# A change to a kernel

A Trainium2 kernel in Tile for eight cores. Each change is traced through the code before it is run; then its result is given, and at the end why.

## The inputs

From the reference program:

~~~python
D_MODEL = 1024
BATCH = 1
SEQ = 512
DEPTH = 1
N_MEM = 256
A_HEADS = 8
A_HEAD_DIM = 64
A_WIDTH = A_HEADS * A_HEAD_DIM
IDX_HEADS = 8
IDX_DIM = 64
TOPK_MAX = 256
Q_BLOCK = 128
CONV_WIDTH = 512
CONV_K = 3
X_HEADS = 4
X_HEAD_DIM = D_MODEL // X_HEADS
D_FF = 2816
ROPE_THETA = 10000.0
EPS = 1e-6
SPLITS = (A_WIDTH, A_HEAD_DIM, A_HEAD_DIM, IDX_HEADS * IDX_DIM, IDX_DIM, IDX_HEADS,
          CONV_WIDTH, CONV_WIDTH, CONV_WIDTH, D_MODEL, D_MODEL)
IN_WIDTH = (A_WIDTH + 2 * A_HEAD_DIM + IDX_HEADS * IDX_DIM + IDX_DIM + IDX_HEADS
            + 3 * CONV_WIDTH + 2 * D_MODEL)
kernel_name = "hybrid_dsa_shortconv_gated_block"
_drawn_inputs = setup_float32
def setup_float32(seed: int = 0) -> dict:
    key = jax.random.key(0)
    ks = iter(jax.random.split(key, 32))
    def w(shape, fan_in):
        return jax.random.normal(next(ks), (DEPTH,) + shape, jnp.float32) * fan_in ** -0.5
    def gain(n):
        return 1.0 + 0.05 * jax.random.normal(next(ks), (DEPTH, n), jnp.float32)
    x = jax.random.normal(next(ks), (BATCH, SEQ, D_MODEL), jnp.float32)
    mem = jax.random.normal(next(ks), (BATCH, N_MEM, D_MODEL), jnp.float32)
    return {
        "x": x,
        "mem": mem,
        "ffn1_pre_g": gain(D_MODEL),
        "ffn1_post_g": gain(D_MODEL),
        "ffn1_w1": w((D_MODEL, D_FF), D_MODEL),
        "ffn1_w3": w((D_MODEL, D_FF), D_MODEL),
        "ffn1_w2": w((D_FF, D_MODEL), D_FF),
        "mix_pre_g": gain(D_MODEL),
        "mix_post_g": gain(D_MODEL),
        "w_in": w((D_MODEL, IN_WIDTH), D_MODEL),
        "conv_w": w((CONV_K, CONV_WIDTH), CONV_K),
        "w_a_out": w((A_WIDTH, D_MODEL), A_WIDTH),
        "w_b_out": w((CONV_WIDTH, D_MODEL), CONV_WIDTH),
        "w_out": w((D_MODEL, D_MODEL), D_MODEL),
        "mem_g": gain(D_MODEL),
        "xattn_pre_g": gain(D_MODEL),
        "xattn_post_g": gain(D_MODEL),
        "xattn_w_q": w((D_MODEL, D_MODEL), D_MODEL),
        "xattn_w_kv": w((D_MODEL, 2 * D_MODEL), D_MODEL),
        "xattn_w_o": w((D_MODEL, D_MODEL), D_MODEL),
        "ffn2_pre_g": gain(D_MODEL),
        "ffn2_post_g": gain(D_MODEL),
        "ffn2_w1": w((D_MODEL, D_FF), D_MODEL),
        "ffn2_w3": w((D_MODEL, D_FF), D_MODEL),
        "ffn2_w2": w((D_FF, D_MODEL), D_FF),
    }
def setup_float32(seed=0):
    import zlib
    import numpy as np
    out = dict(_drawn_inputs(seed))
    spreads = {}
    factors = {'ffn2_pre_g': 3.087, 'ffn2_post_g': 4.123}
    for name, (base, spread) in spreads.items():
        noise = np.random.default_rng([zlib.crc32(name.encode()), seed]).standard_normal(out[name].shape)
        drawn = base * np.exp(spread * noise) if base else spread * noise
        out[name] = __import__('jax').numpy.asarray(drawn.astype(out[name].dtype))
    for name, factor in factors.items():
        out[name] = (out[name] * factor).astype(out[name].dtype)
    return out
def setup_inputs():
    return {k: jnp.asarray(v).astype(jnp.bfloat16) for k, v in setup_float32(0).items()}
~~~

## The kernel

This version passes the check below. Parts that the changes do not touch are left out, as marked.

~~~python
import numpy as np
import ml_dtypes
from concourse import mybir
import concourse.bass as bass
BF = mybir.dt.bfloat16
F32 = mybir.dt.float32
A = mybir.AluOpType
ACTF = mybir.ActivationFunctionType
AX = mybir.AxisListType
P = 128
T = 512
D = 1024
TOK = 64
# ... lines 14 to 20 stand in the diff
        "x": (None, m, None),
        "ffn1_w1": (None, None, m),
        "ffn1_w3": (None, None, m),
        "ffn1_w2": (None, m, None),
# ... lines 25 to 28 left out
def _tables():
    p = np.arange(P)
    ident = np.eye(P, dtype=np.float32)
    dup = (p[:, None] % 64 == p[None, :] % 64).astype(np.float32)
# ... lines 33 to 49 left out
def kernel(tc, ins, outs):
    nc = tc.nc
    V, S, G, PE = nc.vector, nc.scalar, nc.gpsimd, nc.tensor
# ... lines 53 to 56 left out
    groups = [list(range(8))]
    pid = nc.sync.partition_id()
    with tc.sbuf_pool(name="keep", bufs=1) as kp, tc.sbuf_pool(name="work", bufs=2) as wp, tc.psum_pool(name="ps", bufs=7) as pp, tc.psum_pool(name="pw", bufs=1) as pwp, tc.manual_schedule():
        def ps(name):
            t = pp.tile([P, 512], F32, tag="ps", name=name)
            return t
        def load(out, in_):
            nc.sync.dma_start(out=out, in_=in_)
        def pieces(w, src, rows, cols, gates=()):
            n = -(-cols // 712)
            c = -(-cols // n)
            for k in range(rows):
                for row, g in gates:
                    if row == k:
                        S.copy(w[0:1, k, 0:1], g)
                for j in range(0, cols, c):
                    load(w[:, k, j:min(j + c, cols)], src[:, k, j:min(j + c, cols)])
        wps = pwp.tile([P, 512], F32, name="wps")
        def warm(n):
            for _ in range(n):
                PE.matmul(wps[:], lhsT=ident, rhs=cb[:], start=True, stop=True)
        def v3(ap):
            return ap.rearrange("p (k t) -> p k t", t=TOK)
        def fl(t):
            return t[:].rearrange("p k t -> p (k t)")
        def bt(r, n=8):
            return r[:].unsqueeze(1).to_broadcast([P, n, TOK])
        def bg(g, n=8):
            return g.unsqueeze(2).to_broadcast([P, n, TOK])
        def small(nm, n=1, dt=F32):
            return wp.tile([P, n], dt, tag=nm, name=nm)
        B0 = kp.tile([P, 4096], BF, name="B0")
        B1 = kp.tile([P, 4096], BF, name="B1")
        B2 = kp.tile([P, 4096], BF, name="B2")
        def halves(b):
            return [b[:, i * 2048:(i + 1) * 2048].rearrange("p (r f) -> p r f", r=8) for i in range(2)]
        def quarters(b):
            return [b[:, i * 1024:(i + 1) * 1024].rearrange("p (r f) -> p r f", r=8) for i in range(4)]
# ... lines 95 to 100 stand in the diff
        gnames = ["mem_g", "ffn1_post_g", "mix_pre_g", "mix_post_g", "xattn_pre_g", "xattn_post_g", "ffn2_pre_g", "ffn2_post_g"]
        xo = kp.tile([TOK, D], BF, name="xo")
        load(xo[:], ins["x"][0])
        cb = kp.tile([P, 512], BF, name="cb")
        load(cb[:], cb_d[:, :])
        ident, dup, swap, ones = (cb[:, i * P:(i + 1) * P] for i in range(4))
        gv1 = kp.tile([8, P], BF, name="gv1")
        load(gv1[:], ins["ffn1_pre_g"][0, :].rearrange("(o p) -> o p", p=P))
# ... lines 109 to 118 left out
        def ffn_w2(n):
            w2 = kp.tile([P, 3, D], BF, tag="w2", name=n + "w2")
            s2 = ins[n + "_w2"][0]
            pieces(w2, s2[0:256, :].rearrange("(o p) f -> p o f", p=P), 2, D)
            for j in range(2):
                load(w2[0:96, 2, j * 512:(j + 1) * 512], s2[256:352, j * 512:(j + 1) * 512])
            return w2
        f1w13 = ffn_w13("ffn1")
        eps_t = kp.tile([P, 2], F32, name="eps_t")
# ... lines 128 to 137 stand in the diff
                inc = cc.remote_dma_broadcast_einops(dst, src, remote_sem=s, repeat="R p f -> S p R f")
                cc.wait_inc(s, inc, acquire=[dst])
            def alltoall(dst, src):
                s = sems.pop(0)
                inc = cc.remote_dma_broadcast_einops(dst, src, remote_sem=s, rearrange="R p S f -> S p R f")
                cc.wait_inc(s, inc, acquire=[dst])
            g1p = ps("g1p")
# ... lines 145 to 149 left out
            rr = kp.tile([P, TOK], F32, name="rr")
# ... lines 151 to 154 left out
            for i in range(2):
                up = ps("up")
                for k in range(4):
                    PE.matmul(up[:, k * TOK:(k + 1) * TOK], lhsT=xo[:, (i * 4 + k) * P:(i * 4 + k + 1) * P], rhs=ident[0:TOK, 0:TOK], start=True, stop=True)
                ups.append(up)
                if i == 0:
                    PE.matmul(g1p[:, 0:8], lhsT=gv1[:, :], rhs=ident[0:8, 0:8], start=True, stop=True)
                    V.tensor_copy(g1T[:], g1p[:, 0:8])
                sl = slice(4 * i, 4 * i + 4)
                V.tensor_tensor(u1[:, sl, :], v3(up[:, 0:256]), bg(g1T[:, sl], 4), A.mult)
                allgather(u1_r[i], u1[:, sl, :].rearrange("p k t -> p (k t)"))
                S.activation(xsq[:, sl, :], v3(up[:, 0:256]), ACTF.Square)
# ... lines 167 to 175 stand in the diff
            for i in range(2):
                V.tensor_copy(xT[:, 4 * i:4 * i + 4, :], v3(ups[i][:, 0:256]))
            R_all = rr_r[:].rearrange("p r f -> p (r f)")
            warm(4)
            for i, n in enumerate(gnames):
                S.dma_start(out=gv[i * 8:(i + 1) * 8, :], in_=ins[n][0, :].rearrange("(o p) -> o p", p=P))
            S.dma_start(out=gv[64:76, :], in_=ins["conv_w"][0].rearrange("k (c p) -> (k c) p", p=P))
            def wload(name, lo, hi, rows=8, tag=None, gates=()):
                w = kp.tile([P, rows, hi - lo], BF, tag=tag or f"{name}_{lo}", name=f"{name}_{lo}")
                pieces(w, ins[name][0][:, lo:hi].rearrange("(o p) f -> p o f", p=P), rows, hi - lo, gates)
                return w
            memt = [kp.tile([P, D], BF, tag=f"mem{i}", name=f"mem{i}") for i in range(2)]
            for i in range(2):
                for j in range(2):
                    load(memt[i][:, j * 512:(j + 1) * 512], ins["mem"][0, i * P:(i + 1) * P, j * 512:(j + 1) * 512])
            f1w2 = ffn_w2("ffn1")
# ... lines 192 to 200 stand in the diff
            msz = (128, 128, 96)
            CH = ((0, 2), (2, 2), (4, 2), (6, 1), (7, 1))
            def ffn_a(rhs, w13, nm, mid=None):
                w1, w3 = w13
# ... lines 205 to 216 left out
                for k, m, wi in order2:
                    mm(k, m, wi)
                    if (k, wi) == (7, 1):
                        sl = wp.tile([P, T], F32, tag="w2k", bufs=4, name=nm + "silu")
                        h = kp.tile([P, T], BF, tag=f"hid{m}", name=f"{nm}hid{m}")
                        n = msz[m]
                        for q in range(2 if m == 2 else 1):
                            cs = slice(q * 256, q * 256 + 256) if m == 2 else slice(0, 512)
                            V.tensor_tensor(sl[0:n, cs], acc[m, 0][0:n, cs], R_all[0:n, cs], A.mult)
                            S.activation(sl[0:n, cs], sl[0:n, cs], ACTF.Silu)
                        for q in range(2 if m == 2 else 1):
# ... lines 228 to 234 stand in the diff
            def rv1(c):
                d0, n = CH[c]
                return B1[:, d0 * 512:(d0 + n) * 512].rearrange("p (r f) -> p r f", r=8)
            def ffn_b(hid, w2, c):
# ... lines 239 to 241 left out
                else:
                    if c == 3:
                        fs3.append(kp.tile([P, 2, 8, 1, TOK], BF, tag="fs3", name="f1fs3"))
# ... lines 245 to 249 left out
                src = [p_[:].rearrange("p (r t) -> p r t", t=TOK) for p_ in po]
# ... lines 251 to 258 left out
            def post_eps(hss, nm):
                E = kp.tile([P, TOK], F32, tag="E", name=nm)
                V.tensor_scalar(E[:], hss[:], EPS / D, EPS * EPS, A.mult, A.add)
                return E
            class Norm:
                def __init__(self, nm, g1, scale, eps, hb, Sx, g2, E=None):
# ... lines 265 to 269 left out
                    if g2:
                        self.tg = kp.tile([P, 8, TOK], BF, tag="tg_", bufs=1, name=nm + "tg")
                        self.st12 = ps(nm + "st12")
                    self.st0 = ps(nm + "st0")
                def chunk(self, c, F):
                    nm, (d0, n) = self.nm, CH[c]
                    sl = slice(d0, d0 + n)
# ... lines 277 to 280 left out
                    if self.g2:
                        pr = wp.tile([P, 2, 2, TOK], BF, tag="pr", bufs=4, name=nm + "pr")
                        V.tensor_tensor(pr[:, 0:n, 0, :], self.tt[:, sl, :], self.hb[:, sl, :], A.mult)
                        V.tensor_tensor(pr[:, 0:n, 1, :], self.tt[:, sl, :], self.tt[:, sl, :], A.mult)
                        G.tensor_tensor(self.tg[:, sl, :], self.tt[:, sl, :], bg(gcol(self.g2)[:, sl], n), A.mult)
                    self.parts.append((sq, pr))
                def stats(self, c):
                    sq, pr = self.parts[c]
                    n, last = CH[c][1], len(CH) - 1
                    for i in range(n):
                        PE.matmul(self.st0[:, 0:TOK], lhsT=ones, rhs=sq[:, i, :], start=(c == 0 and i == 0), stop=(c == last))
                    if self.g2:
# ... lines 293 to 311 stand in the diff
                        V.tensor_tensor(hg[:, sl], self.tg[:, sl], bt(rb, 4), A.mult)
                        V.tensor_tensor(hg[:, sl], hg[:, sl], xg[:, sl], A.add)
                        if ready:
                            ready(i, hg)
                    a = small("na", TOK)
                    V.tensor_tensor(a[:], self.st12[:, TOK:2 * TOK], r[:], A.mult)
                    V.scalar_tensor_tensor(a[:], self.st12[:, 0:TOK], 2.0, a[:], A.mult, A.add)
                    V.tensor_tensor(a[:], a[:], r[:], A.mult)
                    hss = kp.tile([P, TOK], F32, tag="hss", bufs=2, name=nm + "hss")
                    V.tensor_tensor(hss[:], a[:], self.Sx[:], A.add)
# ... lines 322 to 329 stand in the diff
                    m = kp.tile([P, 8, TOK], F32, tag="fs0", name=nm + "m")
                    G.tensor_tensor(m[:], self.tt[:], bt(r), A.mult)
                    h = kp.tile([P, 8, TOK], F32, tag="h", bufs=2, name=nm + "h")
                    G.tensor_tensor(h[:], m[:], hf[:], A.add)
                    return h
            def next_in(h, gname, nm):
                hb = kp.tile([P, 8, TOK], BF, tag="hb", bufs=2, name=nm + "hb")
                G.tensor_copy(hb[:], h[:])
# ... lines 338 to 348 left out
            mss = kp.tile([P, 4], F32, name="mss")
# ... lines 350 to 356 left out
            wk5t = kp.tile([P, 5, NDT, 128], BF, tag="wk5", name="wk5t")
            wk5 = [wk5t[:, i] for i in range(5)]
# ... lines 359 to 378 left out
            def mem_transpose(k2):
                pt = ps("mpt")
                for k in range(2):
                    for i in range(2):
                        PE.matmul(pt[:, k * 256 + i * P:k * 256 + (i + 1) * P], lhsT=memt[i][:, (k2 * 2 + k) * P:(k2 * 2 + k + 1) * P], rhs=mdg[:, i, :], start=True, stop=True)
                mts.append((k2, pt))
            ffn_b(hid, f1w2, 0)
            mem_stats(0)
# ... lines 387 to 397 stand in the diff
            reds = {}
            def fc(c):
                d0, n = CH[c]
                red = ps("red")
                rv = rv1(c)
                for s in range(8):
                    PE.matmul(red[:, 0:n * TOK], lhsT=ident, rhs=rv[:, s, :], start=(s == 0), stop=(s == 7))
                N1.chunk(c, red[:, 0:n * TOK])
            ffn_b(hid, f1w2, 3)
            ffn_b(hid, f1w2, 4)
            wk_run(2)
# ... lines 409 to 416 stand in the diff
            fc(2)
            N1.stats(1)
            warm(1)
            fc(3)
            N1.stats(2)
            warm(1)
            fc(4)
            N1.stats(3)
            N1.stats(4)
            mem_transpose(0)
            mem_transpose(1)
# ... lines 428 to 434 stand in the diff
                    PE.matmul(pt[0:m, c0:c0 + TOK], lhsT=w[:, k, col:col + m], rhs=x[:, k, :], start=(k == 0), stop=(k == NDT - 1))
            kp5 = ps("kp5")
            for j in range(5):
                proj(kp5, j * TOK, wk5[j], 0, P, hg)
            cr = kp.tile([P, TOK], F32, name="cr")
            sr = kp.tile([P, TOK], F32, name="sr")
            V.tensor_tensor(cr[:], core_t[:, 0:64], r2[:], A.mult)
            V.tensor_tensor(sr[:], core_t[:, 64:128], r2[:], A.mult)
# ... lines 443 to 446 left out
            V.tensor_tensor(ka[:], k5[:, 0:2, :], bt(cr, 2), A.mult)
            V.tensor_tensor(kb[:], k5[:, 2:4, :], bt(sr, 2), A.mult)
            V.tensor_tensor(kvx[:, 0:2, :], ka[:], kb[:], A.add)
            V.tensor_tensor(kvx[:, 2, :], k5[:, 4, :], r2[:], A.mult)
# ... lines 451 to 460 stand in the diff
            for t in range(4):
                proj(qp, t * TOK, w_kq, 128 + t * P, P, hg)
            S.copy(qraw[:, 0:4, :], v3(qp[:, 0:256]))
            mem_evac()
            for k in range(0, 8, 4):
                G.tensor_tensor(mT[:, k:k + 4], mT[:, k:k + 4], gcol("mem_g")[:, k:k + 4].unsqueeze(2).to_broadcast([P, 4, 256]), A.mult)
            wip = ps("wip")
            for k in range(NDT):
                PE.matmul(wip[0:TOK, 0:8], lhsT=hg[:, k, :], rhs=w_kq[:, k, 704:712], start=(k == 0), stop=(k == NDT - 1))
            wcol = kp.tile([P, 4], F32, name="wcol")
            for half in range(2):
                V.tensor_copy(wcol[half * 64:(half + 1) * 64, :].rearrange("p (a b) -> p a b", b=2),
                              wip[0:TOK, 0:8].rearrange("p (b h a) -> p h a b", b=2, h=2)[:, half])
# ... lines 474 to 493 stand in the diff
            for j, (b, t0) in enumerate(JS):
                rp = ps("rp")
                PE.matmul(rp[:], lhsT=qT[b:b + 64, t0:t0 + 2, :], rhs=kvx_r[b:b + 64, :, 64:128], start=True, stop=True)
                rps.append(rp)
            warm(1)
            for j in range(4):
                rl = wp.tile([P, T], BF, tag="rl", bufs=3, name="rl")
                if j % 2 == 0:
                    S.activation(rl[:], rps[j][:], ACTF.Relu)
# ... lines 503 to 508 stand in the diff
                    fill.append(lambda k=k: PE.matmul(pt[:, c0:c0 + TOK], lhsT=w[:, k, col:col + P], rhs=x[:, k, :], start=(k == 0), stop=(k == nk - 1)))
# ... lines 510 to 549 stand in the diff
                G.tensor_tensor(hs[:, :, 0:2], hs[:, :, 0:2], hs[:, :, 2:4], A.add)
                G.tensor_tensor(cext[:, :, 0:2], hs[:, :, 0].rearrange("p (a b) -> p a b", b=2), hs[:, :, 1].rearrange("p (a b) -> p a b", b=2), A.add)
                cwv = gT[:, 64:76]
                z = kp.tile([P, 4, TOK], F32, tag="xq", name="z")
                zt = kp.tile([P, 4, TOK], F32, tag="hid0", name="zt")
                def cw(j):
                    return cwv[:, j * 4:(j + 1) * 4].unsqueeze(2).to_broadcast([P, 4, TOK])
                G.tensor_tensor(z[:], cext[:, :, 0:TOK], cw(0), A.mult)
                G.tensor_tensor(zt[:], cext[:, :, 1:TOK + 1], cw(1), A.mult)
                G.tensor_tensor(z[:], z[:], zt[:], A.add)
# ... lines 560 to 623 stand in the diff
            V.max(m8[:], zz[:])
            oh = small("oh", 8)
            thr = small("thr")
            V.tensor_scalar(oh[:], io8[:], cu[:], None, A.is_equal)
            j8 = small("j8", 8)
            V.tensor_tensor_reduce(j8[:], oh[:], m8[:], 1.0, 0.0, A.mult, A.add, thr[:])
            V.tensor_tensor(thr[:], thr[:], lo[:], A.max)
            mb = kp.tile([P, T], BF, name="mb")
            V.tensor_scalar(mb[:], sh[:], thr[:], -1e30, A.is_lt, A.mult)
# ... lines 633 to 641 left out
            for j, (b, t0) in enumerate(JS):
                lp = ps("lp")
                PE.matmul(lp[:], lhsT=qT[b:b + 64, 4 + t0:6 + t0, :], rhs=kvx_r[b:b + 64, :, 0:64], start=True, stop=True)
                lps.append(lp)
            mkp = ps("mkp")
            for k in range(NDT):
                PE.matmul(mkp[:, 0:256], lhsT=wkv[:, 0, k, :], rhs=mT[:, k, :], start=(k == 0), stop=(k == NDT - 1))
            for mt in range(2):
                for k in range(NDT):
                    PE.matmul(mkp[:, 256 + mt * P:256 + (mt + 1) * P], lhsT=mT[:, k, mt * P:(mt + 1) * P], rhs=wkv[:, 1, k, :], start=(k == 0), stop=(k == NDT - 1))
            ybp = ps("ybp")
            for t in range(8):
# ... lines 654 to 660 stand in the diff
                mx = small(f"mx{j}")
                V.tensor_tensor_reduce(ml[:], lps[j][:], mb[:], -0.125, 3e38, A.add, A.min, mx[:])
                pe = wp.tile([P, T], BF, tag="rl", bufs=3, name="pe")
                sm = small(f"sm{j}")
                S.activation(pe[:], ml[:], ACTF.Exp, bias=mx[:], scale=-1.0, accum_out=sm[:])
                pes.append(pe)
                sms.append(sm)
            def norm_t(j):
                V.reciprocal(sms[j][:], sms[j][:])
# ... lines 670 to 692 left out
            tps.append(norm_t(3))
# ... lines 694 to 696 left out
            pv(2)
            pv(3)
            oT = kp.tile([P, 4, TOK], BF, tag="oT", name="oT")
# ... lines 700 to 710 stand in the diff
                yap = ps("yap")
                for t in range(4):
# ... lines 713 to 719 stand in the diff
                    pt = ps(nm)
                    for i in range(n):
                        for k in range(NDT):
                            PE.matmul(pt[:, i * TOK:(i + 1) * TOK], lhsT=w[:, k, (d0 + i) * P:(d0 + i + 1) * P], rhs=rhs[:, k, :], start=(k == 0), stop=(k == NDT - 1))
                    N.chunk(c, pt[:, 0:n * TOK])
                    if c:
                        N.stats(c - 1)
                N.stats(len(CH) - 1)
                warm(nwarm)
# ... lines 729 to 735 stand in the diff
            xqp = [ps(f"xqp{i}") for i in range(2)]
            for k0 in (0, 4):
                for i in range(2):
                    for t in range(4):
                        for k in range(k0, k0 + 4):
                            PE.matmul(xqp[i][:, t * TOK:(t + 1) * TOK], lhsT=w_xq[:, k, (4 * i + t) * P:(4 * i + t + 1) * P], rhs=ug[:, k, :], start=(t == 0 and k == 0), stop=(t == 3 and k == NDT - 1))
            for i in range(2):
                V.tensor_tensor(xq[:, 4 * i:4 * i + 4], v3(xqp[i][:, 0:256]), bt(r4, 4), A.mult)
            xls = []
            for i in range(2):
                xl = ps("xl")
                for hh in range(2):
                    o, h = 64 * hh, 2 * i + hh
                    for e in range(2):
                        PE.matmul(xl[o:o + 64, 0:256], lhsT=xq[:, 2 * h + e, :], rhs=mkv_r[:, 2 * h + e, 0:256], start=(e == 0), stop=(e == 1))
                xls.append(xl)
# ... lines 752 to 765 stand in the diff
                V.tensor_scalar(xdg[:, i, :], ident, xsm[:, i:i + 1], None, A.mult)
                xtp = ps("xtp")
                for mt in range(2):
                    PE.matmul(xtp[:, mt * P:(mt + 1) * P], lhsT=xpe[:, i, mt * P:(mt + 1) * P], rhs=xdg[:, i, :], start=True, stop=True)
                xtps.append(xtp[:, 0:256].rearrange("p (a b) -> p a b", b=P))
            V.tensor_copy(xpT[:, 0:2, :], xtps[0])
            S.copy(xpT[:, 2:4, :], xtps[1])
            xoa = kp.tile([P, 8, TOK], BF, tag="mA", name="xoa")
            for i in range(2):
                xop2 = ps("xop2")
                for r in range(4):
                    for mt in range(2):
                        PE.matmul(xop2[:, r * TOK:(r + 1) * TOK], lhsT=mkv_r[:, 4 * i + r, 256 + mt * P:256 + (mt + 1) * P], rhs=xpT[:, 2 * i + mt, (r // 2) * 64:(r // 2) * 64 + 64], start=(mt == 0), stop=(mt == 1))
                if i == 0:
                    V.tensor_copy(xoa[:, 0:4], v3(xop2[:, 0:256]))
                else:
                    S.copy(xoa[:, 4:8], v3(xop2[:, 0:256]))
            warm(1)
# ... lines 784 to 790 stand in the diff
            E2 = post_eps(hss3, "E2")
            g4 = gcol("ffn2_post_g")
            fin_r = halves(B0)
            H = 32
# ... lines 795 to 799 left out
            def up_b(a, c, mid=None):
# ... lines 801 to 816 left out
                else:
                    for i in range(2):
# ... lines 819 to 822 left out
                        src = po[:].rearrange("p (e r t) -> p r e t", e=2, t=H)
# ... lines 824 to 830 left out
            def red_b(a, c):
# ... lines 832 to 836 left out
                S.activation(sq[:], F, ACTF.Square)
                V.scalar_tensor_tensor(tt4[:, a, 4 * c:4 * c + 4, :], F, 0.5, g4[:, 4 * c:4 * c + 4].unsqueeze(2).to_broadcast([P, 4, H]), A.mult, A.mult)
                parts[a, c] = sq
            def stat_b(a, c):
                if c == 0:
                    sts[a] = ps(f"n4st{a}")
                for i in range(4):
                    PE.matmul(sts[a][:, 0:H], lhsT=ones, rhs=parts[a, c][:, i, :], start=(c == 0 and i == 0), stop=(c == 1 and i == 3))
# ... lines 845 to 852 stand in the diff
            def fin_b(a):
                fp = ps("fp")
                for g in range(4):
                    for i in range(2):
                        PE.matmul(fp[g * H:(g + 1) * H, i * P:(i + 1) * P], lhsT=h4b[:, a, 2 * g + i, :], rhs=ident, start=True, stop=True, tile_position=(0, g * H))
                fin_s = kp.tile([P, 256], BF, tag=("oT", "yb")[a], name="fin_s")
                V.tensor_copy(fin_s[:], fp[:, 0:256])
                allgather(fin_r[a], fin_s[:])
# ... lines 861 to 877 left out
~~~

## The check

Each version is built for the chip and then run in the instruction-level simulator with its race detector on. The run must end, and the outputs must be finite and agree with the reference within bounds. A version can fail by a data race, a semaphore race, a deadlock, NaN or inf, wrong values, a read of memory that it has not written, or a refusal by the build. The simulator fills memory that was never written with NaN and refuses most reads of bytes that still belong to an earlier tile. Tile gives a tile its slot at its first write; tiles of one tag take their slots in the order in which the code first writes them, while other ready work may be reordered; a deadlock over slots is found when the kernel is built.

## Change 1, to the kernel above

~~~diff
--- before.py
+++ after.py
@@ -14,7 +14,8 @@
 NDT = 8
 FF = 352
 EPS = 1e-6
-NIT = 5
+NIT = 4
+RSQ = ACTF.Abs_reciprocal_sqrt
 def input_shard_spec():
     m = ("core_a", "core_b", "hbm")
     return {
@@ -95,6 +96,8 @@
         u1_r, u2_r = halves(B0), halves(B1)
         rvA, rvB = quarters(B1), quarters(B2)
         mkv_r = B2[:].rearrange("p (r f) -> p r f", r=8)
+        u_r = B0[:].rearrange("p (r f) -> p r f", r=8)
+        g_r = kp.tile([P, 8, 2, TOK], BF, name="g_r")
         kvx_r = kp.tile([P, 8, 192], BF, name="kvx_r")
         rr_r = kp.tile([P, 8, TOK], F32, name="rr_r")
         halo_r = kp.tile([P, 8, 8], BF, name="halo_r")
@@ -128,10 +131,10 @@
         V.memset(eps_t[:, 0:1], EPS)
         V.memset(eps_t[:, 1:2], 4 * EPS)
         dm = kp.tile([P, 2], F32, name="dm")
-        def preload(func, after):
-            S.activation(dm[0:1, 0:1], after, func, scale=0.0)
-        preload(ACTF.Sqrt, eps_t[0:1, 0:1])
-        with tc.collective(replica_groups=groups, shared_outs=[B0[:], B1[:], B2[:], kvx_r[:], halo_r[:], rr_r[:]], sems=21) as cc:
+        def preload(func):
+            S.activation(dm[0:1, 0:1], eps_t[0:1, 0:1], func)
+        preload(RSQ)
+        with tc.collective(replica_groups=groups, shared_outs=[B0[:], B1[:], B2[:], g_r[:], kvx_r[:], halo_r[:], rr_r[:]], sems=23) as cc:
             sems = list(cc.sems)
             def allgather(dst, src):
                 s = sems.pop(0)
@@ -167,9 +170,8 @@
             sxp = ps("sxp")
             for k in range(NDT):
                 PE.matmul(sxp[:, 0:TOK], lhsT=ones, rhs=xsq[:, k, :], start=(k == 0), stop=(k == NDT - 1))
-            S.activation(rr[:], sxp[:, 0:TOK], ACTF.Sqrt, bias=eps_t[:, 0:1], scale=1.0 / D)
-            preload(ACTF.Silu, rr[0:1, 0:1])
-            V.reciprocal(rr[:], rr[:])
+            S.activation(rr[:], sxp[:, 0:TOK], RSQ, bias=eps_t[:, 0:1], scale=1.0 / D)
+            preload(ACTF.Silu)
             allgather(rr_r[:], rr[:])
             Sx = kp.tile([P, TOK], F32, tag="hss", bufs=2, name="Sx")
             V.tensor_copy(Sx[:], sxp[:, 0:TOK])
@@ -192,9 +194,13 @@
             w_kq = wload("w_in", 512, 1224)
             core_t = kp.tile([P, 136], F32, name="core_t")
             load(core_t[:], core_d[bass.ds(pid, 1), :, :].rearrange("o p f -> (o p) f"))
-            w_qa = wload("w_in", 0, 512)
+            w_qc = kp.tile([P, 2, 8, 512], BF, tag="w_16k", name="w_qc")
+            w_qa, w_cb = w_qc[:, 0], w_qc[:, 1]
+            pieces(w_qa, ins["w_in"][0][:, 0:512].rearrange("(o p) f -> p o f", p=P), 8, 512)
             mask_t = kp.tile([P, T], BF, name="mask_t")
             load(mask_t[:], mask_d[bass.ds(pid, 1), :, :].rearrange("o p f -> (o p) f"))
+            mask_b = kp.tile([P, T], BF, name="mask_b")
+            G.tensor_scalar(mask_b[:], mask_t[:], -4.0, None, A.add)
             w_cv = kp.tile([P, 8, 1024], BF, tag="w_in_1736", name="w_in_1736")
             s_cv = ins["w_in"][0][:, 1736:2760].rearrange("(o p) f -> p o f", p=P)
             pieces(w_cv, s_cv, 4, 1024)
@@ -228,7 +234,7 @@
                             cs = slice(q * 256, q * 256 + 256) if m == 2 else slice(0, 512)
                             V.tensor_tensor(h[0:n, cs], sl[0:n, cs], acc[m, 1][0:n, cs], A.mult)
                         hid.append(h)
-                preload(ACTF.Sqrt, sl[0:1, 0:1])
+                preload(RSQ)
                 return hid
             f1fs = {}
             fs3 = []
@@ -293,19 +299,19 @@
                         for i in range(n):
                             PE.matmul(self.st12[:, 0:2 * TOK], lhsT=ones, rhs=pr[:, i, :, :], start=(c == 0 and i == 0), stop=(c == last))
                 def rstd(self):
+                    rb = small("nrb", TOK, BF)
                     r = kp.tile([P, TOK], F32, tag="rstd", bufs=2, name=self.nm + "r")
+                    src, b, sc_ = self.st0[:, 0:TOK], eps_t[:, self.eps:self.eps + 1], 1.0 / D
                     if self.E is not None:
-                        V.scalar_tensor_tensor(r[:], self.st0[:, 0:TOK], 1.0 / D, self.E[:], A.mult, A.add)
-                        S.activation(r[:], r[:], ACTF.Sqrt)
-                    else:
-                        S.activation(r[:], self.st0[:, 0:TOK], ACTF.Sqrt, bias=eps_t[:, self.eps:self.eps + 1], scale=1.0 / D)
-                    V.reciprocal(r[:], r[:])
-                    return r
+                        var = small("nvar", TOK)
+                        V.scalar_tensor_tensor(var[:], src, sc_, self.E[:], A.mult, A.add)
+                        src, b, sc_ = var[:], 0.0, 1.0
+                    S.activation(rb[:], src, RSQ, bias=b, scale=sc_)
+                    S.activation(r[:], src, RSQ, bias=b, scale=sc_)
+                    return rb, r
                 def finish(self, xg, ready=None, mid=None):
                     nm = self.nm
-                    r = self.rstd()
-                    rb = small("nrb", TOK, BF)
-                    V.tensor_copy(rb[:], r[:])
+                    rb, r = self.rstd()
                     hg = kp.tile([P, 8, TOK], BF, tag="hg", bufs=1, name=nm + "hg")
                     for i in range(2):
                         sl = slice(4 * i, 4 * i + 4)
@@ -322,8 +328,7 @@
                     if mid:
                         mid()
                     r2 = kp.tile([P, TOK], F32, tag="rstd2", bufs=2, name=nm + "r2")
-                    S.activation(r2[:], hss[:], ACTF.Sqrt, bias=eps_t[:, 0:1], scale=1.0 / D)
-                    V.reciprocal(r2[:], r2[:])
+                    S.activation(r2[:], hss[:], RSQ, bias=eps_t[:, 0:1], scale=1.0 / D)
                     return hg, r2, r, hss
                 def residual(self, r, hf):
                     nm = self.nm
@@ -387,11 +392,10 @@
             wk_run(4)
             ffn_b(hid, f1w2, 1)
             mem_stats(1)
-            S.activation(mss[:, 2:4], mss[:, 0:2], ACTF.Sqrt, bias=eps_t[:, 0:1], scale=1.0 / D)
+            S.activation(mss[:, 2:4], mss[:, 0:2], RSQ, bias=eps_t[:, 0:1], scale=1.0 / D)
             wk_run(5)
             ffn_b(hid, f1w2, 2)
             wk_run(3)
-            V.reciprocal(mss[:, 2:4], mss[:, 2:4])
             for i in range(2):
                 V.tensor_scalar(mdg[:, i, :], ident, mss[:, 2 + i:3 + i], None, A.mult)
             N1 = Norm("n1", "ffn1_post_g", 0.5, 0, xT, Sx, "mix_pre_g", post_eps(Sx, "E1"))
@@ -409,8 +413,7 @@
             fc(0)
             S.copy(w_cv[0:1, 4, 0:1], f1fs[4][0:1, 4, 0, 0:1])
             pieces(w_cv[:, 4:8], s_cv[:, 4:8], 4, 1024)
-            w_cb = wload("w_in", 1224, 1736)
-            w_g = [wload("w_in", 2760, 3784)]
+            pieces(w_cb, ins["w_in"][0][:, 1224:1736].rearrange("(o p) f -> p o f", p=P), 8, 512)
             fc(1)
             N1.stats(0)
             warm(1)
@@ -428,7 +431,7 @@
             mem_transpose(2)
             warm(2)
             hg, r2, r1, hss1 = N1.finish(xs["xg"], None, mem_evac)
-            preload(ACTF.Exp, r2[0:1, 0:1])
+            preload(ACTF.Exp)
             mem_transpose(3)
             def proj(pt, c0, w, col, m, x):
                 for k in range(NDT):
@@ -451,10 +454,14 @@
             allgather(kvx_r[:], fl(kvx))
             u = kp.tile([P, 8, TOK], BF, tag="u", name="u")
             G.tensor_tensor(u[:], hg[:], bt(r2), A.mult)
+            allgather(u_r, fl(u))
+            w_g = kp.tile([P, 8, 256], BF, name="w_g")
+            for k in range(0, 8, 2):
+                load(w_g[:, k:k + 2], ins["w_in"][0, k * P:(k + 2) * P, bass.ds(pid * 256 + 2760, 256)].rearrange("(o p) f -> p o f", p=P))
+            w_bo = wload("w_b_out", 0, D, rows=4, tag="wk5")
             for i in range(2):
                 for k in range(0, 8, 4):
                     load(wkv[:, i, k:k + 4], ins["xattn_w_kv"][0, k * P:(k + 4) * P, bass.ds(pid * P + i * D, P)].rearrange("(o p) f -> p o f", p=P))
-            w_g.append(wload("w_in", 3784, 4808))
             qraw = kp.tile([P, 8, TOK], BF, tag="hid2", name="qraw")
             qT = kp.tile([P, 8, TOK], BF, name="qT")
             qp = ps("qp")
@@ -474,20 +481,21 @@
             wsel = kp.tile([P, 4, P], BF, name="wsel")
             for j in range(4):
                 V.tensor_scalar(wsel[:, j, :], dup, wcol[:, j:j + 1], None, A.mult)
-            warm(3)
             proj(qp, 4 * TOK, w_qa, 0, P, hg)
             qsp = ps("qsp")
             PE.matmul(qsp[:, 0:256], lhsT=swap, rhs=qraw[:, 0:4, :].rearrange("p k t -> p (k t)"), start=True, stop=True)
             def rope(o):
                 q1 = wp.tile([P, 4, TOK], F32, tag="q1", bufs=1, name="q1")
                 q2 = wp.tile([P, 4, TOK], F32, tag="q2", bufs=1, name="q2")
-                V.tensor_tensor(q1[:], qraw[:, o:o + 4, :], bt(cr, 4), A.mult)
-                V.tensor_tensor(q2[:], v3(qsp[:, o * TOK:(o + 4) * TOK]), bt(sr, 4), A.mult)
-                V.tensor_tensor(qT[:, o:o + 4, :], q1[:], q2[:], A.add)
-            rope(0)
+                return [lambda: V.tensor_tensor(q1[:], qraw[:, o:o + 4, :], bt(cr, 4), A.mult),
+                        lambda: V.tensor_tensor(q2[:], v3(qsp[:, o * TOK:(o + 4) * TOK]), bt(sr, 4), A.mult),
+                        lambda: V.tensor_tensor(qT[:, o:o + 4, :], q1[:], q2[:], A.add)]
+            for f in rope(0):
+                f()
             for t in range(1, 4):
                 proj(qp, (4 + t) * TOK, w_qa, t * P, P, hg)
             S.copy(qraw[:, 4:8, :], v3(qp[:, 256:512]))
+            warm(5)
             JS = ((0, 0), (0, 2), (64, 0), (64, 2))
             sc = ps("sc")
             rps = []
@@ -503,6 +511,8 @@
                 else:
                     V.tensor_scalar(rl[:], rps[j][:], 0.0, None, A.max)
                 PE.matmul(sc[:], lhsT=wsel[:, j, :], rhs=rl[:], start=(j == 0), stop=(j == 3))
+            w_ao = wload("w_a_out", 0, D, rows=4, tag="w_in_512")
+            w_o = wload("w_out", 0, D)
             fill = []
             def q_proj(pt, c0, w, col, x, nk=NDT):
                 for k in range(nk):
@@ -510,40 +520,58 @@
             def run(n):
                 for _ in range(min(n, len(fill))):
                     fill.pop(0)()
+            DL = 0.00196
+            steps, wd = [], 2.02
+            for n in (7, 7, 7):
+                steps.append((n, wd / n))
+                wd = wd / n
+            steps.append((5, (wd + 2 * DL) / 5))
+            offs = [kp.tile([P, 3], F32, name=f"off{it}") for it in range(NIT)]
+            lo = small("lo")
+            V.memset(lo[:], -1.01)
+            for it, (n, d) in enumerate(steps):
+                for half in range(2):
+                    for e in range(n // 2):
+                        v = (half * (n // 2) + e + 1) * d
+                        V.memset(offs[it][half * 64:half * 64 + 64, e:e + 1], v - 1.01 if it == 0 else v + 4.0 - DL if it == NIT - 1 else v)
+            io8 = kp.tile([P, 8], F32, name="io8")
+            for i in range(8):
+                V.memset(io8[:, i:i + 1], 258.0 + 2 * i)
             bmax = small("bmax")
             V.tensor_reduce(bmax[:], sc[:], AX.X, A.max, apply_absolute_value=True)
             V.tensor_scalar(bmax[:], bmax[:], 1e-30, None, A.max)
             V.reciprocal(bmax[:], bmax[:])
+            shb = kp.tile([P, T], BF, tag="mg", name="shb")
+            V.scalar_tensor_tensor(shb[:], sc[:], bmax[:], mask_b[:], A.mult, A.add)
             sh = kp.tile([P, T], F32, tag="mem1", name="sh")
-            V.scalar_tensor_tensor(sh[:], sc[:], bmax[:], mask_t[:], A.mult, A.add)
             PE.matmul(qsp[:, 256:512], lhsT=swap, rhs=qraw[:, 4:8, :].rearrange("p k t -> p (k t)"), start=True, stop=True)
             cvp = ps("cvp")
             for i in range(8):
                 q_proj(cvp, i * TOK, w_cv, i * P, u)
             run(64)
+            cbp = ps("cbp")
+            for i in range(4):
+                q_proj(cbp, i * TOK, w_cb, i * P, u)
+            gp = []
+            for i in range(2):
+                gp.append(ps(f"gp{i}"))
+                for k in range(NDT):
+                    fill.append(lambda i=i, k=k: PE.matmul(gp[i][:], lhsT=w_g[:, k, i * P:(i + 1) * P], rhs=u_r[:, :, k * TOK:(k + 1) * TOK], start=(k == 0), stop=(k == NDT - 1)))
+            np_all = ps("np")
             cv = kp.tile([P, 8, TOK], F32, tag="mem0", name="cv")
             cj = kp.tile([P, T], BF, tag="mA", name="cj")
-            cja = kp.tile([P, T], BF, tag="mg", name="cja")
-            off = kp.tile([P, 2], F32, name="off")
-            for half in range(2):
-                for e in range(2):
-                    V.memset(off[half * 64:half * 64 + 64, e:e + 1], float(half * 2 + e + 1))
-            io8 = kp.tile([P, 8], F32, name="io8")
-            for i in range(8):
-                V.memset(io8[:, i:i + 1], 258.0 + 2 * i)
-            lo0, w = 2.99, 2.02
-            th2 = small("th2", 2)
-            V.tensor_scalar(th2[:], off[:], w / 5, lo0, A.mult, A.add)
-            lo = small("lo")
-            V.memset(lo[:], lo0)
+            cja = kp.tile([P, T], BF, name="cja")
+            rope4 = rope(4)
             st = {}
             def ev0():
                 S.copy(cv[:], v3(cvp[:]))
+                S.activation(sh[:], sc[:], ACTF.Copy, scale=bmax[:])
                 cext = kp.tile([P, 4, TOK + 2], F32, tag="hid1", name="cext")
                 G.tensor_tensor(cext[:, :, 2:], cv[:, 0:4, :], cv[:, 4:8, :], A.mult)
                 halo_s = kp.tile([P, 4, 2], BF, name="halo_s")
                 G.tensor_copy(halo_s[:], cext[:, :, TOK:TOK + 2])
                 allgather(halo_r[:], halo_s[:].rearrange("p a b -> p (a b)"))
+                G.tensor_tensor(sh[:], sh[:], mask_t[:], A.add)
                 hs = wp.tile([P, 8, 8], F32, tag="hsel", bufs=1, name="hsel")
                 G.tensor_tensor(hs[:], halo_r[:].rearrange("p r f -> p f r"), core_t[:, 128:136].unsqueeze(1).to_broadcast([P, 8, 8]), A.mult)
                 G.tensor_tensor(hs[:, :, 0:4], hs[:, :, 0:4], hs[:, :, 4:8], A.add)
@@ -560,64 +588,63 @@
                 G.tensor_tensor(zt[:], cext[:, :, 2:TOK + 2], cw(2), A.mult)
                 G.tensor_tensor(z[:], z[:], zt[:], A.add)
                 st["z"] = z
-                cbp = ps("cbp")
-                for i in range(4):
-                    q_proj(cbp, i * TOK, w_cb, i * P, u)
-                st["cbp"] = cbp
             def ev1():
                 cvb = kp.tile([P, 4, TOK], F32, tag="mkv_s", name="cvb")
-                S.copy(cvb[:], v3(st["cbp"][:, 0:256]))
+                S.copy(cvb[:], v3(cbp[:, 0:256]))
                 yb = kp.tile([P, 4, TOK], BF, tag="yb", name="yb")
                 G.tensor_tensor(yb[:], st["z"][:], cvb[:], A.mult)
                 st["yb"] = yb
-                st["gp"] = []
-                for i in range(2):
-                    gp = ps("gp")
-                    for t in range(8):
-                        q_proj(gp, t * TOK, w_g[i], t * P, u)
-                    st["gp"].append(gp)
-            tg = [kp.tile([P, 8, TOK], BF, name=f"tg{i}") for i in range(2)]
+            g_s = kp.tile([P, 8, 2, TOK], BF, name="g_s")
             def gate(i):
-                S.activation(tg[i][:], v3(st["gp"][i][:]), ACTF.Tanh, scale=0.5)
-            evs = [lambda: (ev0(), rope(4)), ev1, lambda: None, lambda: gate(0), lambda: None]
-            for it in range(NIT):
-                cnt = small("cnt", 2)
-                sp = small("sp", 2, BF)
-                S.activation(cja[:], sh[:], ACTF.Sign, bias=th2[:, 1:2], scale=-1.0, accum_out=cnt[:, 1:2])
-                V.tensor_scalar(cj[:], sh[:], th2[:, 0:1], None, A.is_ge, A.add, accum_out=cnt[:, 0:1])
-                V.tensor_scalar(sp[:, 0:1], cnt[:, 0:1], 127.5, None, A.is_ge)
-                run(32)
-                np_ = ps("np")
-                PE.matmul(np_[:, 0:1], lhsT=dup, rhs=sp[:, 0:1], start=True, stop=False)
-                base = small("base", 2)
+                S.activation(g_s[:, :, i, :], gp[i][:].rearrange("p (r t) -> p r t", t=TOK), ACTF.Tanh, scale=0.5)
+            evs = [ev0, ev1, lambda: None, lambda: gate(0)]
+            fills = [32, 4, 4, 4]
+            th = offs[0]
+            for it, (n, d) in enumerate(steps):
+                src, nv = (shb, 2) if n == 7 else (sh, 1)
+                cnt = small("cnt", 3)
+                sp = small("sp", 3, BF)
+                S.activation(cja[:], src[:], ACTF.Sign, bias=th[:, nv:nv + 1], scale=-1.0, accum_out=cnt[:, nv:nv + 1])
+                for e in range(nv):
+                    V.tensor_scalar(cj[:], src[:], th[:, e:e + 1], None, A.is_ge, A.add, accum_out=cnt[:, e:e + 1])
+                base = small("base", 3)
                 if it < NIT - 1:
-                    V.scalar_tensor_tensor(base[:], off[:], -w * 4 / 25, th2[:], A.mult, A.add)
+                    V.tensor_scalar(base[:], offs[it + 1][:], lo[:], None, A.add)
                 else:
-                    V.tensor_scalar(base[:, 0:1], lo[:], w / 5, None, A.add)
-                V.tensor_scalar(sp[:, 1:2], cnt[:, 1:2], 257.0, None, A.is_le)
-                PE.matmul(np_[:, 0:1], lhsT=dup, rhs=sp[:, 1:2], start=False, stop=True)
+                    V.tensor_scalar(base[:, 0:1], lo[:], d, None, A.add)
+                V.tensor_scalar(sp[:, 0:nv], cnt[:, 0:nv], 127.5, None, A.is_ge)
+                run(fills[it])
+                np_ = np_all[:, it:it + 1]
+                for e in range(nv):
+                    PE.matmul(np_, lhsT=dup, rhs=sp[:, e:e + 1], start=(e == 0), stop=False)
+                V.tensor_scalar(sp[:, nv:nv + 1], cnt[:, nv:nv + 1], 257.0, None, A.is_le)
+                PE.matmul(np_, lhsT=dup, rhs=sp[:, nv:nv + 1], start=False, stop=True)
                 if it < NIT - 1:
-                    th2 = small("th2", 2)
-                    V.scalar_tensor_tensor(th2[:], np_[:, 0:1].to_broadcast([P, 2]), w / 5, base[:], A.mult, A.add)
+                    th = small("th", 3)
+                    V.scalar_tensor_tensor(th[:], np_.to_broadcast([P, 3]), d, base[:], A.mult, A.add)
                 else:
                     hi = small("hi")
-                    V.scalar_tensor_tensor(hi[:], np_[:, 0:1], w / 5, base[:, 0:1], A.mult, A.add)
+                    V.scalar_tensor_tensor(hi[:], np_, d, base[:, 0:1], A.mult, A.add)
                 lo_n = small("lo")
-                V.scalar_tensor_tensor(lo_n[:], np_[:, 0:1], w / 5, lo[:], A.mult, A.add)
+                V.scalar_tensor_tensor(lo_n[:], np_, d, lo[:], A.mult, A.add)
                 lo = lo_n
-                w = w / 5
+                if it == NIT - 2:
+                    lo_n = small("lo")
+                    V.tensor_scalar(lo_n[:], lo[:], 4.0 - DL, None, A.add)
+                    lo = lo_n
+                if it < 3:
+                    rope4[it]()
                 evs[it]()
             cu = small("cu")
             S.activation(cja[:], sh[:], ACTF.Sign, bias=hi[:], scale=-1.0, accum_out=cu[:])
             run(1000)
-            w_bo = wload("w_b_out", 0, D, rows=4, tag="wk5")
-            w_ao = wload("w_a_out", 0, D, rows=4, tag="w_in_512")
-            w_o = wload("w_out", 0, D, tag="w_in_1736")
-            w_xq = wload("xattn_w_q", 0, D, tag="w_in_2760")
-            w_xo = wload("xattn_w_o", 0, D, tag="w_in_3784")
+            w_xq = wload("xattn_w_q", 0, D, tag="w_in_1736")
+            w_xo = wload("xattn_w_o", 0, D, tag="w_16k")
             f2w13 = ffn_w13("ffn2")
             f2w2 = ffn_w2("ffn2")
             gate(1)
+            alltoall(g_r[:].rearrange("p r i t -> p r (i t)"), g_s[:].rearrange("p r i t -> p r (i t)"))
+            tg_ = g_r[:].rearrange("p r i t -> p (r i) t")
             zz = wp.tile([P, T], F32, tag="w2k", bufs=4, name="zz")
             V.scalar_tensor_tensor(zz[:], sh[:], hi[:], sh[:], A.is_lt, A.mult)
             m8 = small("m8", 8)
@@ -654,7 +681,7 @@
                 for k in range(4):
                     PE.matmul(ybp[:, t * TOK:(t + 1) * TOK], lhsT=w_bo[:, k, t * P:(t + 1) * P], rhs=st["yb"][:, k, :], start=(k == 0), stop=(k == 3))
             mB = kp.tile([P, 8, TOK], BF, tag="hid1", name="mB")
-            pTp = kp.tile([P, 4, 512], BF, tag="w_in_1224", name="pT")
+            pTp = kp.tile([P, 4, 512], BF, name="pT")
             pes, sms, dgs = [], [], []
             def soft(j):
                 ml = wp.tile([P, T], F32, tag="w2k", bufs=4, name="ml")
@@ -700,11 +727,11 @@
             V.tensor_copy(oT[0:64], v3(op_[0:64, 0:256]))
             S.copy(oT[64:128], v3(op_[64:128, 256:512]))
             warm(2)
-            V.scalar_tensor_tensor(fl(mB), fl(tg[1]), 1.0, ybp[:], A.add, A.mult)
+            V.scalar_tensor_tensor(mB[:], tg_[:, 8:16], 1.0, v3(ybp[:]), A.add, A.mult)
             mkv_s = kp.tile([P, 512], BF, name="mkv_s")
             S.copy(mkv_s[:], mkp[:])
             allgather(mkv_r, mkv_s[:])
-            preload(ACTF.Sqrt, sms[3][0:1, 0:1])
+            preload(RSQ)
             mA = kp.tile([P, 8, TOK], BF, tag="mA", name="mA")
             mg = kp.tile([P, 8, TOK], BF, tag="mg", name="mg")
             for i in range(2):
@@ -713,7 +740,7 @@
                     for k in range(4):
                         PE.matmul(yap[:, t * TOK:(t + 1) * TOK], lhsT=w_ao[:, k, (i * 4 + t) * P:(i * 4 + t + 1) * P], rhs=oT[:, k, :], start=(k == 0), stop=(k == 3))
                 sl = slice(4 * i, 4 * i + 4)
-                V.scalar_tensor_tensor(mA[:, sl, :].rearrange("p k t -> p (k t)"), tg[0][:, sl, :].rearrange("p k t -> p (k t)"), 1.0, yap[:, 0:256], A.add, A.mult)
+                V.scalar_tensor_tensor(mA[:, sl, :], tg_[:, sl, :], 1.0, v3(yap[:, 0:256]), A.add, A.mult)
                 V.tensor_tensor(mg[:, sl, :], mA[:, sl, :], mB[:, sl, :], A.add)
             def dense(w, rhs, nm, N, nwarm=5):
                 for c, (d0, n) in enumerate(CH):
@@ -729,7 +756,7 @@
             N2 = Norm("n2", "mix_post_g", 1.0, 1, hb1, hss1, "xattn_pre_g")
             dense(w_o, mg, "M", N2)
             ug, r4, r3, hss2 = N2.finish(xg2)
-            preload(ACTF.Exp, r4[0:1, 0:1])
+            preload(ACTF.Exp)
             h2 = N2.residual(r3, h1)
             hb2, xg3 = next_in(h2, "ffn2_pre_g", "h2")
             xq = kp.tile([P, 8, TOK], BF, tag="xq", name="xq")
@@ -752,14 +779,14 @@
             warm(6)
             xmx = small("xmx", 2)
             xsm = small("xsm", 2)
-            xpe = kp.tile([P, 2, 256], BF, tag="tg0", name="xpe")
+            xpe = kp.tile([P, 2, 256], BF, name="xpe")
             xdg = kp.tile([P, 2, P], BF, name="xdg")
-            xpT = kp.tile([P, 4, P], BF, tag="tg1", name="xpT")
+            xpT = kp.tile([P, 4, P], BF, name="xpT")
             for i in range(2):
                 V.tensor_reduce(xmx[:, i:i + 1], xls[i][:, 0:256], AX.X, A.max)
                 V.tensor_scalar(xmx[:, i:i + 1], xmx[:, i:i + 1], -0.0625, None, A.mult)
                 S.activation(xpe[:, i, :], xls[i][:, 0:256], ACTF.Exp, bias=xmx[:, i:i + 1], scale=0.0625, accum_out=xsm[:, i:i + 1])
-            preload(ACTF.Sqrt, xsm[0:1, 1:2])
+            preload(RSQ)
             xtps = []
             for i in range(2):
                 V.reciprocal(xsm[:, i:i + 1], xsm[:, i:i + 1])
@@ -784,7 +811,7 @@
             N3 = Norm("n3", "xattn_post_g", 1.0, 0, hb2, hss2, "ffn2_pre_g")
             dense(w_xo, xoa, "C", N3, 12)
             fg, r6, r5, hss3 = N3.finish(xg3, lambda i, t: allgather(u2_r[i], t[:, i * 4:i * 4 + 4, :].rearrange("p k t -> p (k t)")))
-            preload(ACTF.Silu, r6[0:1, 0:1])
+            preload(ACTF.Silu)
             allgather(rr_r[:], r6[:])
             h3 = N3.residual(r5, h2)
             hid = ffn_a(lambda k: u2_r[k // 4][:, :, (k % 4) * TOK:(k % 4 + 1) * TOK], f2w13, "f2")
@@ -845,8 +872,7 @@
             def fin_a(a):
                 r7 = kp.tile([P, H], F32, tag="rstd", bufs=2, name="r7")
                 V.scalar_tensor_tensor(r7[:], sts[a][:, 0:H], 1.0 / D, E2[:, a * H:(a + 1) * H], A.mult, A.add)
-                S.activation(r7[:], r7[:], ACTF.Sqrt)
-                V.reciprocal(r7[:], r7[:])
+                S.activation(r7[:], r7[:], RSQ)
                 h4t = wp.tile([P, 8, H], F32, tag="q1", bufs=1, name="h4t")
                 V.tensor_tensor(h4t[:], tt4[:, a], r7[:].unsqueeze(1).to_broadcast([P, 8, H]), A.mult)
                 V.tensor_tensor(h4b[:, a], h4t[:], h3v[:, a], A.add)
~~~

### Trace

1. The hunks, in order.
- Header: NIT 5→4, new `RSQ`.
- Buffers: `u_r` is a view of B0, `g_r` is [P,8,2,64] bf16; sems 21→23, `g_r` joins `shared_outs`.
- `preload` loses its `after` operand; Sqrt plus reciprocal becomes `RSQ` everywhere (`rr`, `rstd`, `r2`, `mss`, `r7`).
- Weights: `w_qa`/`w_cb` share tag `w_16k`; `mask_b` is new; the two 1024-wide gate weights become one `w_g` [P,8,256]; `w_bo`, `w_ao`, `w_o` load earlier.
- Search: `steps` (7,7,7,5), `offs` four [P,3] tiles, `shb` bf16 (tag `mg`), `sh` made later on S and G.
- PSUM: `cbp`, `gp0`, `gp1`, `np` are created before the search; `np_all` columns replace one tile per trip.
- Gates: `g_s`, an alltoall, `tg_`; `pT`, `xpe`, `xpT` get their own tags.

2. RSQ. `rr` = RSQ(sxp/D + eps) is what Sqrt then reciprocal gave, as the name says. In `rstd`, `rb` and `r` both come from the same `src`; with `E` the sum is formed in `var` first, and `b, sc_ = 0.0, 1.0` follow. `mss[:, 2:4]` is written by S before the `mdg` reads of `mss[:, 2 + i:3 + i]`. The dropped reciprocals have no reader left waiting. `preload` reads `eps_t[0:1, 0:1]`, written by `V.memset(eps_t[:, 0:1], EPS)` before the first call. The Trainium skill warns about the accuracy of `Rsqrt` and `Reciprocal`; it does not name this function.

3. B0 reuse: can a fast core's `allgather(u_r, fl(u))` land while a slow core still reads `u1_r`? `u` comes from `hg`, which comes from N1 over all chunks, and `fc` sums `rv[:, s, :]` from all eight cores (`for s in range(8)`). Each core sends those pieces after `hid`, which its `ffn_a` produced by consuming `u1_r`. So each sender has heard from every reader. The later `fin_r` writes into B0 come long after the gate alltoall, which needs every core's `gp`. The two added collectives match the two added semaphores.

4. Gate layout. Core r loads columns 2760 + 256r, so (r,i) is gate block 2r+i. `rhs=u_r[:, :, k*TOK:(k+1)*TOK]` is [P,8,64], 512 columns, one bank. `g_s[:, :, i, :]` is (destination, t), the alltoall exchanges destination for source, and `(r i)` gives blocks 0..15; 0:8 were the first gate and 8:16 the second. This agrees with the old `tg[0]`, `tg[1]`.

5. PSUM slots and fill counts. `run(64)` drains the 64 `cvp` matmuls. Then `fill` holds 32 for `cbp` and 16 for `gp`. Trip 0 runs 32 (cbp complete), trips 1 and 2 run 4 each (gp0 complete), trip 3 runs 4 of gp1, and `gate(0)` reads gp0 in trip 3; `ev1` reads `cbp` in trip 1. `run(1000)` finishes gp1 before `gate(1)`. Live at most: sc, qsp, cvp, cbp, gp0, gp1, np = 7 of 7, and the `rps` tiles are consumed earlier. `sc` is freed by `ev0`, `qsp` by `rope4`. First writes go cbp, np, gp0, gp1, so no slot waits on a later tile.

6. `np_all` columns in one bank. Each group opens with `start=(e == 0)` and closes before the next trip opens column it+1. The start clears bits of the whole bank, but earlier columns are finished, and the skill says the data stays. No sum is lost.

7. Weight tags. `w_ao` in `w_in_512` holds 4·1024·2 = 8192 B against 8·712·2 = 11392 B; `w_kq` was last read for `wip`, already issued. `w_bo` takes `wk5` after `kp5`. `w_xo` takes `w_16k` (16 KiB) after `run(1000)`, hence after all `cbp` matmuls. Space: two 16 KiB gate weights go, one 16 KiB `w_o` and small tiles come; growth is small or negative.

8. The search by hand. d0 = 2.02/7 = 0.2886, d1 = 0.0412, d2 = 0.00589, final d = (0.00589+0.00392)/5 = 0.00196. With n = 7 there are six thresholds, three columns in each half; `nv = 2` go to V and column 2 to S, and the two `dup` halves add to 0..6. `th` = np·d + offs + lo is the new lower bound plus offset. The change to `sh` adds 4−DL in both `offs[3]` and `lo`. DL covers a bf16 half step of 2^-9 below 1. The arithmetic is sound.

9. Which columns of `offs` are written? `offs` are [P,3] for every `it`. The loop is `for e in range(n // 2)`: for n = 7 that is e = 0,1,2, all three columns. For it = 3, n = 5, so 5 // 2 = 2, and e = 0,1: only columns 0 and 1 of `off3` get a memset. Column 2 has no writer; the names `off0`..`off3` differ, the tiles are keep tiles with their own slots, and no other printed line writes them.

10. Is column 2 read? Trip 2: `it < NIT - 1` is 2 < 3, true, so `V.tensor_scalar(base[:], offs[it + 1][:], lo[:], None, A.add)` reads all three columns of `offs[3]`. Column 2 is unwritten on all 128 partitions. If the read went through, `base[:, 2]` would become NaN, and `V.scalar_tensor_tensor(th[:], np_.to_broadcast([P, 3]), d, base[:], ...)` would carry it to `th[:, 2]`. Trip 3 has nv = 1 and uses `th[:, 0:1]` and `th[:, 1:2]` only, so the NaN would not reach an output; but the read itself happens on every schedule and every core.

11. Other partial tiles. In trip 3 `cnt` and `sp` are written in columns 0 and 1 and read as `0:nv` and `nv:nv+1`; `base` is written and read only in column 0. Those close. In trips 0 and 1 `offs[1]` and `offs[2]` are fully written.

12. `sh`: S writes it from `sc`, then G adds `mask_t` in place in `ev0`; its first reader after that is trip 3. `shb` reads `mask_b`, written by G early on. Ordered by the tile dependencies.

13. Weighing: collectives, slots and gate layout hold on the printed lines. The one certain fault is the trip 2 read of column 2 of `off3`, never written. It is met at the read, before any NaN could spread. The forecast is therefore a read of unwritten memory; a report as NaN on the way is the near alternative, and a pass is possible only if the check ignores a value that nothing uses.

Verdict before the run: it reads memory that it has not written, or goes out of bounds (chance of passing: 8 in 100).

### Result

The version read memory that it had not written, or went out of bounds.

~~~text
concourse.bass_interp.WorkerFailure: Worker process crashed during simulation: 4 (exit code 1), 5 (exit code 1), 6 (exit code 1)
Worker 4 raised RuntimeError: Attempt to read data for sbuf tensor off3_800 (id: 97) accessed memory that's partially uninitialized
(The other workers' errors are in this exception's `raised`, and on stderr.)
~~~

## Trying a fix

Steps 9 and 10 found it: `off3` in the message is `offs[3]`, column 2 of which no memset writes, and trip 2 reads it into `base[:]`. A repair must keep each read to the `n // 2` columns of the coming trip; `th` needs the same width.

~~~diff
--- before.py
+++ after.py
@@ -610,5 +610,6 @@
                 base = small("base", 3)
                 if it < NIT - 1:
-                    V.tensor_scalar(base[:], offs[it + 1][:], lo[:], None, A.add)
+                    m = steps[it + 1][0] // 2
+                    V.tensor_scalar(base[:, 0:m], offs[it + 1][:, 0:m], lo[:], None, A.add)
                 else:
                     V.tensor_scalar(base[:, 0:1], lo[:], d, None, A.add)
@@ -622,5 +623,5 @@
                 if it < NIT - 1:
                     th = small("th", 3)
-                    V.scalar_tensor_tensor(th[:], np_.to_broadcast([P, 3]), d, base[:], A.mult, A.add)
+                    V.scalar_tensor_tensor(th[:, 0:m], np_.to_broadcast([P, m]), d, base[:, 0:m], A.mult, A.add)
                 else:
                     hi = small("hi")
~~~

`m` is 3 in trips 0 and 1 and 2 in trip 2, so every column read from `offs`, `base` and `th` has been written. Trip 3 uses only `th` columns 0 and 1. No tile grows and no instruction is added. What remains is what the stopped run never reached: the final bracket of about 0.00196 must leave at most eight candidates, and the gate exchange must be ordered. Both look sound, so a pass is likely. Chance of passing: 86 in 100.

The patched version passed the check.

The run confirms that no read of an unwritten column remains, though not on a chip. This cures the fault and gives up nothing. Neither hunk was run alone. "A repair must keep each read to the `n // 2` columns" is too strong: a memset of the third column would also serve. "must leave at most eight candidates" is false: `V.max(m8[:], zz[:])` needs the wanted one among the eight largest below `hi`.

## Why change 1 failed

A VectorE read of a whole tile needs a write of every column it covers, even where a later instruction ignores the result; the simulator's refusal of unwritten bytes sets that rule. Before the change, `off` was `[P, 2]`, `for e in range(2)` filled both columns in each half, and each read of `off[:]` found them written.

On a chip, the code shows only the checker objecting (not run there). In trip 3 `nv` is 1, so only `th[:, 0:1]` and `th[:, 1:2]` are used, and the stray value in `th[:, 2]` reaches nothing.

The trace in hindsight. The verdict before the run was right. Steps 9 and 10 decide the case and hold; the message names neither the column nor the trip, which come from the code. Step 3 rests partly on left-out lines: the sends of the `ffn_b` pieces and the reads of `u1_r` in `ffn_a` are not printed. The slot order, the gate alltoall and the buffer reuse of steps 3 to 7 stand unchanged in the patched version, so the check accepted them there; that says nothing about a chip. The trace named no second fault, and the run showed none.

To carry over. When a loop with a varying count fills part of a fixed-width tile, compare the columns written for the smallest count with the width of every whole-tile read, including the read made one trip earlier through `offs[it + 1]`.
